# A change to a kernel

A Trainium2 kernel in raw Bass. Each change is traced through the code before it is run; then its result is given, and at the end why.

## The inputs

From the reference program:

~~~python
D_MODEL = 1024
BATCH = 1
SEQ = 512
DEPTH = 2
DEC_BATCH = 8
DEC_SEQ = 8
PAST_LEN = 256
PAGE_SIZE = 128
POOL_WIDTH = D_MODEL // 4
POOL_WINDOWS = (2, 4, 8, 16)
POOL_GROUP_W = POOL_WIDTH // len(POOL_WINDOWS)
POOL_KEEP = max(POOL_WINDOWS) - 1
GMLP_WIDTH = D_MODEL // 4
GMLP_GROUPS = 4
GMLP_GROUP_W = GMLP_WIDTH // GMLP_GROUPS
CHUNK = 128
N_HEADS = 8
HEAD_DIM = 64
N_KV_HEADS = 2
GQA = N_HEADS // N_KV_HEADS
NSA_WIDTH = N_HEADS * HEAD_DIM
ROT_DIM = HEAD_DIM // 4
ROPE_THETA = 500000.0
CMP_LEN = 32
CMP_STRIDE = 16
CMP_HIDDEN = 2 * HEAD_DIM
SEL_LEN = 64
SEL_TOPN = 16
WINDOW = 512
Q_BLOCK = 128
N_EXPERTS = 16
N_EXPERT_GROUPS = 4
EXPERTS_PER_GROUP = N_EXPERTS // N_EXPERT_GROUPS
TOP_K = 2
D_EXPERT = D_MODEL // 4
DN_ALPHA = (2 * DEPTH) ** 0.25
DN_BETA = (8 * DEPTH) ** -0.25
LN_EPS = 1e-5
NEG_INF = -1e30
FORCE = 1e9
IN_SPLITS = (POOL_WIDTH, GMLP_WIDTH, GMLP_WIDTH, NSA_WIDTH, 6 * N_KV_HEADS * HEAD_DIM, 3 * N_HEADS, 3 * D_MODEL)
~~~

The reference program's inputs, by name, type and shape:

~~~text
x_prompt: float32 [1, 512, 1024]
x_sample: float32 [8, 8, 1024]
cache_cmp_kv: float32 [2, 20, 128, 2, 2, 64]
cache_sel_kv: float32 [2, 20, 128, 2, 2, 64]
state_win_kv: float32 [2, 8, 256, 2, 2, 64]
state_pool: float32 [2, 8, 15, 256]
page_table: int32 [8, 2]
w_in: float32 [2, 1024, 5144]
pool_w: float32 [2, 4, 64, 64]
pool_scale: float32 [2, 256]
gmlp_ln_g: float32 [2, 256]
gmlp_ln_b: float32 [2, 256]
gmlp_ws: float32 [2, 4, 128, 128]
gmlp_bs: float32 [2, 4, 128]
cmp_pe: float32 [2, 2, 32, 64]
cmp_w1: float32 [2, 2, 2048, 128]
cmp_b1: float32 [2, 2, 128]
cmp_w2: float32 [2, 2, 128, 64]
w_branch_pool: float32 [2, 256, 1024]
w_branch_gmlp: float32 [2, 256, 1024]
w_branch_nsa: float32 [2, 512, 1024]
w_out: float32 [2, 1024, 1024]
ln1_g: float32 [2, 1024]
ln1_b: float32 [2, 1024]
ln2_g: float32 [2, 1024]
ln2_b: float32 [2, 1024]
w_router: float32 [1024, 16]
b_router: float32 [16]
w_gate: float32 [2, 16, 1024, 256]
w_up: float32 [2, 16, 1024, 256]
w_down: float32 [2, 16, 256, 1024]
~~~

## The kernel

This version passes the check below. Parts that the changes do not touch are left out, as marked.

~~~python
from contextlib import ExitStack
import numpy as np
import concourse.bass as bass
from concourse import mybir
F32 = mybir.dt.float32
I32 = mybir.dt.int32
ALU = mybir.AluOpType
ACT = mybir.ActivationFunctionType
AX = mybir.AxisListType
D, SEQ, L = 1024, 512, 2
B, TS, PAST, PAGE = 8, 8, 256, 128
NS = B * TS
TOK = SEQ + NS
KT_D = D // 128
NT = SEQ // 128
TILES = [128] * NT + [NS]
NTT = len(TILES)
WIN = (2, 4, 8, 16)
KEEP = 15
HD, NH, NKV, GQA = 64, 8, 2, 4
# ... lines 21 to 31 left out
NG = XC // CS
NB = NG - 2
UW = NG
MAXCH = 24
SLOTS = MAXCH * 128
# ... lines 37 to 87 left out
        sb, sr = np.arange(B * KEEP) // KEEP, np.arange(B * KEEP) % KEEP - KEEP
        bst.append((sb[:, None] == kb[None]) & (sr[:, None] > kt[None] - w))
        bst[-1] = bst[-1] / float(w)
        same = kb[:, None] == kb[None]
# ... lines 92 to 114 left out
class Steps:
    def __init__(self, eng, sem):
        self.eng, self.sem, self.n = eng, sem, 0
    def after(self, ins):
        self.n += 1
        ins.then_inc(self.sem, 1)
        self.eng.wait_ge(self.sem, self.n)
class Ctx:
    pass
def build(nc, io):
    with ExitStack() as ctx:
        k = Ctx()
        k.nc, k.io = nc, io
        def sb(name, shape, dt=F32):
            return ctx.enter_context(nc.sbuf_tensor(name, shape, dt))
        k.sems = []
        def sem(name):
            s = ctx.enter_context(nc.semaphore(name))
            k.sems.append(s)
            return s
        k.sem = sem
# ... lines 136 to 138 left out
        k.xT = sb("xT", [128, KT_D, TOK])
        k.oT = sb("oT", [128, KT_D, TOK])
        k.pt = sb("page_ids", [1, B * PAST // PAGE], I32)
        k.tokid = sb("tokid", [128, NTT], I32)
        k.zero = sb("zero", [128, SLOTS // 128], I32)
        k.zrow = sb("zero_row", [128, 256])
        k.mk = sb("mask16", [128, 5 * 128], mybir.dt.bfloat16)
        k.wr = sb("w_router", [128, KT_D, E])
        k.br = sb("b_router", [128, E])
        k.ps = ctx.enter_context(nc.psum_tensor("ps", [128, 8, 512], F32))
        k.ident = k.c["ident"]
        first_in, k.rows_cleared = sem("first_inputs_in"), sem("expert_rows_cleared")
        k.const_in, k.x_in = sem("constants_in"), sem("x_in")
        k.sems.clear()
        dve_s, act_s, pool_s = sem("dve_step"), sem("act_step"), sem("pool_step")
        k.dve, k.act, k.pool = Steps(nc.vector, dve_s), Steps(nc.scalar, act_s), Steps(nc.gpsimd, pool_s)
        prologue(k, first_in)
        nc.all_engine_barrier(sems_to_clear=range(pool_s.num, pool_s.num + 1))
        k.pool.n = 0
        with nc.Fori(0, L) as layer:
            k.layer = layer
            with ExitStack() as phase:
                def sp(name, shape, dt=F32):
                    return phase.enter_context(nc.sbuf_tensor(name, shape, dt))
                k.z = sp("z", [128, NTT, TM])
# ... lines 164 to 172 stand in the diff
                k.gsr = sp("gates_by_row", [128, 2, NKV, 3])
                with ExitStack() as early:
                    def se(name, shape, dt=F32):
                        return early.enter_context(nc.sbuf_tensor(name, shape, dt))
                    k.XT = se("XT", [128, 2, XC])
# ... lines 178 to 189 left out
def prologue(k, first_in):
    nc, io = k.nc, k.io
    with nc.Block() as block:
        @block.sync
        def _(sp):
            sp.dma_start(k.pt[:, :], io["page_table"]).then_inc(first_in, 16)
            sp.dma_start(k.xT[:, :, :], io["x0T"]).then_inc(first_in, 16)
            sp.dma_start(k.tokid[:, :], io["tokid"]).then_inc(first_in, 16)
            sp.dma_start(k.wr[:, :, :], io["w_router"].rearrange("(k p) e -> p k e", p=128)).then_inc(first_in, 16)
            sp.dma_start(k.br[:, :], io["br"]).then_inc(first_in, 16)
            sp.dma_start(k.const[:, :], io["consts"]).then_inc(k.const_in, 16)
            sp.dma_start(k.x[:, 0:NT, :], io["xp"].rearrange("(i p) d -> p i d", p=128)).then_inc(k.x_in, 16)
            sp.dma_start(k.x[0:NS, NT, :], io["xs"]).then_inc(k.x_in, 16)
            sp.wait_ge(first_in, 16 * 5)
        @block.gpsimd
        def _(pool):
            pool.memset(k.zero[:, :], 0)
            k.pool.after(pool.memset(k.zrow[:, :], 0.0))
        @block.scalar
        def _(act):
            act.wait_ge(k.pool.sem, 1)
            act.wait_ge(k.x_in, 32)
            src = k.zrow[:, :].unsqueeze(1).broadcast_to([128, SLOTS // 128 * 4, 256])
            act.dma_start(io["ys"].rearrange("(p c) (q e) -> p (c q) e", p=128, e=256), src).then_inc(k.rows_cleared, 16)
def project(k):
    nc, io, l, ps = k.nc, k.io, k.layer, k.ps
    sem = k.sem
    wtm_in = [sem(f"wtm_in{n}") for n in range(2)]
    wu_in, small_in, states_in = sem("wu_in"), sem("small_in"), sem("states_in")
    k.pages_in = sem("cmp_pages_in")
    z_done, z_out, u_done, u_out = sem("z_done"), sem("z_out"), sem("u_done"), sem("u_out")
    z_cleared = sem("z_cleared")
    roped, t_done, t_out = sem("roped"), sem("t_done"), sem("t_out")
    stat_ready, rstd_ready, vn_ready, gate_tanh = (sem("vstat_ready"), sem("vrstd_ready"), sem("vn_ready"),
                                                   sem("gate_tanh"))
    k.stored = sem("stored")
    k.n_stored = 0
# ... lines 227 to 233 stand in the diff
        block = ctx.enter_context(nc.Block())
        @block.sync
        def _(sp):
            for n in range(NCH):
# ... lines 238 to 242 left out
                if n == 0:
                    for j in range(B * PAST // PAGE):
                        page = sp.value_load(k.pt[0:1, j:j + 1], min_val=0, max_val=N_POOL - 1)
                        sp.dma_start(k.XT[:, :, SEQ + j * PAGE:SEQ + (j + 1) * PAGE],
                                     io["cmp_pages"][l, page]).then_inc(k.pages_in, 16)
                    for h in range(NKV):
                        sp.dma_start(k.XT[h * HD:(h + 1) * HD, :, XC - CL:XC], io["peT"][l]).then_inc(k.pages_in, 16)
                if n == 1:
                    sp.dma_start(k.small[:, :], io["small"][l]).then_inc(small_in, 16)
                    sp.dma_start(k.spool[0:B * KEEP, :], io["state_pool2"][l]).then_inc(small_in, 16)
            sp.dma_start(io["o_win_s"][l, :, 0:PAST - TS, :], io["state_win"][l, :, TS:PAST, :]).then_inc(k.stored, 16)
            sp.dma_start(io["o_pool_s"][l, :, 0:KEEP - TS, :], io["state_pool"][l, :, TS:KEEP, :]).then_inc(k.stored, 16)
            sp.wait_ge(roped, 2)
            for c, (op, os) in enumerate([("o_cmp_p", "o_cmp_s"), ("o_sel_p", "o_sel_s"), ("o_win_p", None)]):
                cols = slice(KV0 + 256 * c, KV0 + 256 * (c + 1))
                sp.dma_start(io[op][l].rearrange("(i p) c -> p i c", p=128), k.z[:, 0:NT, cols]).then_inc(k.stored, 16)
                if os:
                    sp.dma_start(io[os][l], k.z[0:NS, NT, cols]).then_inc(k.stored, 16)
                else:
                    for b in range(B):
                        sp.dma_start(io["o_win_s"][l, b, PAST - TS:PAST, :],
                                       k.z[b * TS:(b + 1) * TS, NT, cols]).then_inc(k.stored, 16)
            sp.wait_ge(z_out, NCH * NTT)
            sp.dma_start(io["o_pool_p"][l], k.z[128 - KEEP:128, NT - 1, A0:A0 + 256]).then_inc(k.stored, 16)
            for b in range(B):
                sp.dma_start(io["o_pool_s"][l, b, KEEP - TS:KEEP, :],
                               k.z[b * TS:(b + 1) * TS, NT, A0:A0 + 256]).then_inc(k.stored, 16)
            sp.wait_ge(vn_ready, 1)
            sp.dma_start(io["o_gmlp_s"][l], k.vn[0:NS, NT, :]).then_inc(k.stored, 16)
# ... lines 272 to 277 stand in the diff
            pool.tensor_tensor(rs[:, :], rs[:, :], k.c["mhalf"], ALU.pow).then_inc(rstd_ready, 1)
        k.n_stored = 2 + 5 + B + 1 + B + 1
        @block.tensor
        def _(pe):
# ... lines 282 to 295 left out
            for m in range(2):
                for kk in range(KT_D):
                    pe.matmul(ps[:, 4 + m, :], wu[:, kk, m * 128:(m + 1) * 128], k.xT[:, kk, 0:SEQ],
                              start=(kk == 0), stop=(kk == KT_D - 1))
                for kk in range(KT_D):
                    last = pe.matmul(ps[:, 6 + m, 0:NS], wu[:, kk, m * 128:(m + 1) * 128], k.xT[:, kk, SEQ:TOK],
# ... lines 302 to 308 left out
            for u in range(4 + 4):
                if u == 4:
                    pe.wait_ge(roped, 2)
                for i in range(NT):
                    if u < 4:
                        src = k.z[:, i, Q0 + u * 128:Q0 + (u + 1) * 128]
                    else:
                        col = KV0 + (256, 512, 0, 128)[u - 4]
                        src = k.z[:, i, col:col + 128]
                    last = pe.transpose(ps[:, u, i * 128:(i + 1) * 128], src, k.ident)
                last.then_inc(t_done, 1)
            pe.wait_ge(t_out, 2)
            for u in range(4):
                src = k.z[0:NS, NT, Q0 + u * 128:Q0 + (u + 1) * 128]
                last = pe.transpose(ps[:, 0, u * NS:(u + 1) * NS], src, k.ident[0:NS, 0:NS])
            last.then_inc(t_done, 1)
            for u in range(2):
                col = KV0 + 256 * (u + 1)
                last = pe.transpose(ps[:, 1, u * NS:(u + 1) * NS], k.z[0:NS, NT, col:col + 128], k.ident[0:NS, 0:NS])
            last.then_inc(t_done, 1)
        @block.scalar
        def _(act):
            act.wait_ge(z_cleared, 1)
            def z_copy(n):
                for i, rows in enumerate(TILES):
                    j = n * NTT + i
                    act.wait_ge(z_done, j + 1)
                    act.copy(k.z[0:rows, i, n * CW:(n + 1) * CW], ps[0:rows, j % 4, 0:CW]).then_inc(z_out, 1)
            z_copy(0)
            z_copy(1)
            z_copy(2)
            for m in range(2):
                act.wait_ge(u_done, m + 1)
                act.copy(k.uT[:, m, 0:SEQ], ps[:, 4 + m, :])
                act.copy(k.uT[:, m, SEQ:TOK], ps[:, 6 + m, 0:NS]).then_inc(u_out, 1)
            z_copy(3)
            act.wait_ge(z_out, NCH * NTT)
            act.activation(k.gates[:, :, :], k.z[:, :, G0:G0 + 24], ACT.Tanh, scale=0.5).then_inc(gate_tanh, 1)
            for u in range(8):
# ... lines 348 to 361 stand in the diff
                def half(o):
                    return k.z[:, :, base:base + n * HD].rearrange("p i (h d) -> p i h d", d=HD)[:, :, :, o:o + 8]
                cos = k.c["cos"].rearrange("p (i d) -> p i d", i=NTT).unsqueeze(2).broadcast_to([128, NTT, n, 8])
                sin = k.c["sin"].rearrange("p (i d) -> p i d", i=NTT).unsqueeze(2).broadcast_to([128, NTT, n, 8])
                t = [rt[:, a, 0:NTT * n * 8].rearrange("p (i h d) -> p i h d", i=NTT, h=n) for a in range(4)]
# ... lines 367 to 369 left out
                k.dve.after(dve.tensor_tensor(t[3], half(0), sin, ALU.mult))
# ... lines 371 to 374 left out
            rope(Q0, NH, HD).then_inc(roped, 1)
            dve.wait_ge(roped, 1)
            dve.wait_ge(z_out, 3 * NTT)
            for c in range(3):
                last = rope(KV0 + 256 * c, NKV, HD)
                if c < 2:
                    k.dve.after(last)
# ... lines 382 to 385 left out
            k.dve.after(last)
# ... lines 387 to 393 left out
            k.dve.after(last)
            dve.wait_ge(small_in, 32)
            k.dve.after(dve.tensor_tensor(k.vn[:, :, :], k.vn[:, :, :],
                                          k.s["vg"].unsqueeze(1).broadcast_to([128, NTT, 256]), ALU.mult))
            dve.tensor_tensor(k.vn[:, :, :], k.vn[:, :, :],
                              k.s["vb"].unsqueeze(1).broadcast_to([128, NTT, 256]), ALU.add).then_inc(vn_ready, 1)
            dve.wait_ge(gate_tanh, 1)
            dve.tensor_scalar(k.gates[:, :, :], k.gates[:, :, :], 0.5, 0.5, ALU.mult, ALU.add)
def mixers(k):
    nc, io, l, ps, c = k.nc, k.io, k.layer, k.ps, k.c
    sem = k.sem
# ... lines 405 to 407 left out
    u_done, u1_out, x_ready, th_ready, hid_ready = (sem("cmp_u_done"), sem("cmp_u1_out"), sem("cmp_x_ready"),
                                                    sem("cmp_tanh_ready"), sem("cmp_hid_ready"))
    gr_done, kc_done = sem("gate_rows_done"), sem("kc_done")
    with ExitStack() as ctx:
# ... lines 412 to 418 stand in the diff
        bias = sb("cmp_bias", [128, 4])
        spare = k.oT[:, 4:8, :].rearrange("p a t -> p (a t)")
        xh, th, hid = (spare[:, n * 4 * NB:(n + 1) * 4 * NB].rearrange("p (n m) -> p n m", n=4) for n in range(3))
        hrep = sb("hrep", [128, NKV, 4, 32])
        gt = sb("gate_tmp", [128, 2, NKV, 3, 4])
        block = ctx.enter_context(nc.Block())
        BANK = [[0, 1], [3, 4]]
        @block.sync
        def _(sp):
            for h in range(NKV):
                sp.dma_start(w1[h * HD:(h + 1) * HD, :, :, :], io["w1"][l]).then_inc(w1_in, 16)
        @block.tensor
        def _(pe):
            for g in range(4):
                p, half = g // 2, slice(64 * (g % 2), 64 * (g % 2) + 64)
                col = slice(A0 + 64 * g, A0 + 64 * g + 64)
# ... lines 435 to 441 left out
                pe.matmul(out, k.spool[0:B * KEEP, 64 * g:64 * g + 64], c["bst"][0:B * KEEP, g * 64:g * 64 + 64],
                          start=True, stop=False)
                last = pe.matmul(out, k.z[0:NS, NT, col], c["bnew"][0:NS, g * 64:g * 64 + 64], start=False, stop=True)
# ... lines 445 to 466 left out
            pe.wait_ge(k.pages_in, 16 * (B * PAST // PAGE + NKV))
            for kv in range(2):
                for a in range(2):
                    for r in range(CS):
                        for h in range(NKV):
                            hs = slice(h * HD, (h + 1) * HD)
                            last = pe.matmul(ps[:, BANK[h][kv], a * UW:(a + 1) * UW], w1[hs, kv, a * CS + r, :],
                                             k.XT[hs, kv, r:XC:CS], start=(r == 0), stop=(r == CS - 1))
                last.then_inc(u_done, 1)
            pe.wait_ge(hid_ready, 1)
            for h in range(NKV):
                pe.matmul(ps[h * HD:(h + 1) * HD, 5, 0:NB], k.s["w2"][:, 0:64], hid[:, h, :], start=True, stop=True)
            pe.wait_ge(hid_ready, 2)
            for h in range(NKV):
                pe.matmul(ps[:, 7, h * HD:(h + 1) * HD], hrep[:, h, :, :].rearrange("p i c -> p (i c)"),
                          k.s["w2"][:, 64:128], start=True, stop=True)
                last = pe.matmul(ps[:, 7, 128 + h * HD:192 + h * HD], hid[:, 2 + h, 32:NB], k.s["w2"][:, 64:128],
                                 start=True, stop=True)
            last.then_inc(kc_done, 1)
        @block.scalar
        def _(act):
            for n in range(4):
                kv, h = n // 2, n % 2
                act.wait_ge(u_done, kv + 1)
                act.copy(u1[:, n, :], ps[:, BANK[h][kv], UW:2 * UW]).then_inc(u1_out, 1)
# ... lines 492 to 498 stand in the diff
            s = k.s
            dve.tensor_tensor(wmT[:, :, :], s["wsT"].rearrange("p (g t) -> p g t", g=4),
                              c["gm"].unsqueeze(1).broadcast_to([128, 4, 128]), ALU.mult)
            dve.tensor_tensor(wmsT[0:NS, :, :].rearrange("p g (b t) -> p g b t", b=B),
                              s["wss"][0:NS].rearrange("p (g t) -> p g t", g=4).unsqueeze(2).broadcast_to([NS, 4, B, TS]),
                              c["gms"][0:NS].rearrange("p (b t) -> p b t", b=B).unsqueeze(1).broadcast_to([NS, 4, B, TS]),
# ... lines 505 to 510 left out
            dve.tensor_copy(dT[:, :, 0:SEQ], ps[:, 0:2, :])
            dve.tensor_copy(dT[:, :, SEQ:TOK], ps[:, 2, 0:128].rearrange("p (a t) -> p a t", a=2)).then_inc(d_out, 1)
            dve.wait_ge(mix_done, 1)
            bs = s["bsT"].rearrange("p (a t) -> p a t", a=2)
            for p in range(2):
                dve.tensor_tensor(k.oT[:, 2 + p, 0:SEQ].rearrange("p (i t) -> p i t", i=NT),
                                  ps[:, 3 + p, :].rearrange("p (i t) -> p i t", i=NT),
                                  bs[:, p, :].unsqueeze(1).broadcast_to([128, NT, 128]), ALU.add)
            for p in range(2):
                last = dve.tensor_tensor(k.oT[:, 2 + p, SEQ:TOK].rearrange("p (b t) -> p b t", b=B),
                                         ps[:, 5, 64 * p:64 * p + 64].rearrange("p (b t) -> p b t", b=B),
                                         bs[:, p, 0:TS].unsqueeze(1).broadcast_to([128, B, TS]), ALU.add)
            last.then_inc(mix_out, 1)
            dve.wait_ge(mix_out, 1)
            dve.tensor_tensor(k.oT[:, 2:4, :], k.oT[:, 2:4, :], k.uT[:, :, :], ALU.mult)
# ... lines 526 to 554 left out
            dve.tensor_copy(hrep[:, :, :, :], hid[:, 2:4, 0:32].unsqueeze(2).broadcast_to([128, NKV, 4, 32])).then_inc(hid_ready, 1)
            dve.wait_ge(kc_done, 1)
            dve.tensor_scalar(k.vcs[:, :, :], ps[:, 7, 128:256].rearrange("p (h d) -> p h d", h=2), 0.5, None, ALU.mult)
            for h in range(NKV):
                dve.scalar_tensor_tensor(k.vblk[:, h, :, :],
                                         ps[:, 7, h * HD:(h + 1) * HD].unsqueeze(1).broadcast_to([128, 4, HD]), 0.5,
                                         c["blk"].unsqueeze(2).broadcast_to([128, 4, HD]), ALU.mult, ALU.mult)
def attention(k):
    nc, io, l, ps, c = k.nc, k.io, k.layer, k.ps, k.c
    sem = k.sem
    LAG_T, LAG_V = 2, 3
    units = []
    for t in range(NT):
        units.append(("cmp", t, 0, 0, 0))
        units += [("kv", t, kvh, i, br) for kvh in range(NKV) for i in range(GQA) for br in range(2)]
    for g in range(2):
        for kvh in range(NKV):
            units.append(("scmp", g, kvh, 0, 0))
            units += [("skv", g, kvh, 0, br) for br in range(2)]
# ... lines 574 to 577 left out
        return n % 2 == 1
    def copied(eng, n):
        if on_act(n):
            eng.wait_ge(pt_by_act, len([m for m in range(n + 1) if on_act(m)]))
        else:
            eng.wait_ge(pt_by_dve, len([m for m in range(n + 1) if not on_act(m)]))
# ... lines 584 to 590 stand in the diff
            return ctx.enter_context(nc.sbuf_tensor(name, shape, F32))
        sel = sb("sel_pages", [128, B, 2, 256])
        win = sb("win_rows", [128, B, 2, 256])
        P = sb("probs", [128, 3, 512])
# ... lines 595 to 603 left out
        block = ctx.enter_context(nc.Block())
        past = (sel, win)
        def vcol(br, kvh):
            return slice(KV0 + 256 * (br + 1) + 128 + kvh * HD, KV0 + 256 * (br + 1) + 128 + (kvh + 1) * HD)
        @block.sync
        def _(sp):
            for j in range(B * PAST // PAGE):
                page = sp.value_load(k.pt[0:1, j:j + 1], min_val=0, max_val=N_POOL - 1)
                sp.dma_start(sel[:, j // 2, j % 2, :], io["sel_pages"][l, page]).then_inc(sel_in, 16)
            sp.dma_start(win[:, :, :, :], io["win_rows"][l]).then_inc(win_in, 16)
        @block.tensor
# ... lines 615 to 621 stand in the diff
                    lo, hi, m = {"kv": (t * 128, (t + 1) * 128, 128), "scmp": (0, 128, 256 + 128 * t),
                                 "skv": (256, 320, 512 + 64 * t)}[kind]
# ... lines 624 to 653 stand in the diff
                bank = 3 + n % 2
                if kind == "cmp":
                    pe.wait_ge(pm_ready, t + 1)
                pe.wait_ge(p_ready, n + 1)
# ... lines 658 to 660 left out
                for a in range(w):
                    last = pe.transpose(ps[:, bank, a * 128:(a + 1) * 128], P[:, n % 3, a * 128:(a + 1) * 128], k.ident)
                if kind == "skv":
                    last = pe.transpose(ps[0:64, bank, 256:384], P[:, n % 3, 256:320], k.ident)
                last.then_inc(pt_done, 1)
            def values(n):
                kind, t, kvh, i, br = units[n]
# ... lines 668 to 671 left out
                if kind == "cmp":
                    for h in range(NKV):
                        last = pe.matmul(ps[:, 5, h * 256:(h + 1) * 256], pt[:, h * 128:(h + 1) * 128],
                                         k.vblk[:, h, :, :].rearrange("p i d -> p (i d)"), start=True, stop=True)
                elif kind == "kv":
                    out = ps[:, 6 + br, (kvh * 4 + i) * HD:(kvh * 4 + i + 1) * HD]
                    for a in range(t + 1):
                        last = pe.matmul(out, pt[:, a * 128:(a + 1) * 128], k.z[:, a, vcol(br, kvh)],
# ... lines 680 to 708 left out
        def copy_probs(eng, copy, n, done):
            kind, t, kvh, i, br = units[n]
# ... lines 711 to 719 left out
        def _(act):
            def probs(n):
                kind, t, kvh, i, br = units[n]
                act.wait_ge(masked, n + 1)
                if n >= 3:
                    act.wait_ge(pt_done, n - 2)
                if kind == "cmp":
                    act.activation(P[:, n % 3, 0:256], sc[:, :], ACT.Exp).then_inc(p_ready, 1)
                    return
                w = {"kv": (t + 1) * 128, "scmp": 128, "skv": 320}[kind]
                g = group[n] % 2
                if kind == "kv":
                    d = den[:, g, br + 1, kvh * 4 + i:kvh * 4 + i + 1]
                else:
                    d = den[:, g, (0 if kind == "scmp" else br + 1), kvh:kvh + 1]
                act.activation(P[:, n % 3, 0:w], ps[:, n % 3, 0:w], ACT.Exp, bias=mx[:, n % 3:n % 3 + 1],
                               accum_out=d).then_inc(p_ready, 1)
            for n in range(NU + 2):
                if n < NU:
                    probs(n)
                if n >= 2 and on_act(n - 2):
                    copy_probs(act, act.copy, n - 2, pt_by_act)
            for i in range(GQA):
                act.wait_ge(ot_done, i + 1)
                act.copy(k.oT[:, 4 + i, 0:SEQ], ps[:, i, :])
        @block.vector
        def _(dve):
            step = k.dve.after
            def mask(n):
                kind, t, kvh, i, br = units[n]
# ... lines 750 to 769 left out
            def finish(gr):
                dve.wait_ge(av_done, last_of[gr] + 1)
                dve.wait_ge(p_ready, last_of[gr] + 1)
                if gr < NT:
                    n, gates = 8, k.gates[:, gr, :].rearrange("p (h c) -> p c h", c=3)
                    dst = otm[:, gr, :].rearrange("p (i h d) -> p h i d", i=4, h=2)
                else:
                    n, gates = 2, k.gsr[:, gr - NT, :, :].rearrange("p h c -> p c h")
                    dst = osm[:, gr - NT, :]
# ... lines 779 to 791 left out
                dve.tensor_tensor(dst, a[0], a[2], ALU.add).then_inc(o_out, 1)
# ... lines 793 to 800 left out
            dve.wait_ge(ot_done, GQA + 1)
            src = ps[:, 4, 0:256].rearrange("p (b i t) -> p b i t", b=B, i=4)
            for i in range(GQA):
                dve.tensor_copy(k.oT[:, 4 + i, SEQ:TOK].rearrange("p (b t) -> p b t", b=B), src[:, :, i, :])
class Norm:
    def __init__(self, k, name, row, eps, ctx):
        self.k, self.eps = k, eps
        sem = k.sem
        self.summed, self.rstd_ready = sem(name + "_stats"), sem(name + "_rstd")
        self.scaled, self.ready = sem(name + "_scaled"), sem(name + "_ready")
        self.t_done, self.t_out, self.vec_in = sem(name + "_t_done"), sem(name + "_t_out"), sem(name + "_vec_in")
# ... lines 812 to 817 left out
    def load(self, eng):
        src = self.k.io["ln"][self.k.layer, self.row:self.row + 2, :].unsqueeze(0).broadcast_to([128, 2, D])
        eng.dma_start(self.vec[:, :, :], src).then_inc(self.vec_in, 16)
# ... lines 821 to 832 left out
    def scale(self, dve, i):
# ... lines 834 to 845 left out
    def transposes(self, pe, i):
        k, rows = self.k, TILES[i]
        pe.wait_ge(self.ready, i + 1)
        if i:
            pe.wait_ge(self.t_out, i)
# ... lines 851 to 854 left out
    def copies(self, act, i):
# ... lines 856 to 860 left out
        last.then_inc(self.t_out, 1)
def merge(k):
    nc, io, l, ps = k.nc, k.io, k.layer, k.ps
    sem = k.sem
# ... lines 865 to 869 left out
    with ExitStack() as ctx:
        def sb(name, shape):
            return ctx.enter_context(nc.sbuf_tensor(name, shape, F32))
# ... lines 873 to 878 left out
        block = ctx.enter_context(nc.Block())
# ... lines 880 to 882 left out
        def _(sp):
            for m in range(KT_D):
                if m >= RING:
                    sp.wait_ge(gb_done, 3 * (m - RING + 1))
                sp.dma_start(wm[:, m % RING, :], io["wm"][l, m]).then_inc(wm_in[m % RING], 16)
                if m == RING:
                    sp.dma_start(wo[:, :, :], io["wo"][l]).then_inc(wo_in, 16)
            norm.load(sp)
            for i, rows in enumerate(TILES):
                sp.wait_ge(norm.ready, i + 1)
                sp.dma_start(io["x1"][i * 128:i * 128 + rows, :], k.x[0:rows, i, :]).then_inc(x1_stored, 16)
        @block.tensor
        def _(pe):
# ... lines 896 to 933 left out
        def _(act):
            for u in range(NU):
                base = 3 * (u % 2)
                act.wait_ge(gb_done, u + 1)
                if u >= 2:
                    act.wait_ge(b_out, u - 1)
                act.activation(tg[:, u % 2, 0:SEQ], ps[:, base, :], ACT.Tanh, scale=0.5)
                act.activation(tg[:, u % 2, SEQ:TOK], ps[:, base + 2, 0:NS], ACT.Tanh, scale=0.5).then_inc(g_ready, 1)
            for i in range(NTT):
                norm.copies(act, i)
        @block.vector
        def _(dve):
            for u in range(NU):
                m, b, base = u // 3, u % 3, 3 * (u % 2)
                dve.wait_ge(g_ready, u + 1)
                dst = mT[:, m, :] if b == 0 else part[:, :]
# ... lines 950 to 961 left out
            dve.wait_ge(k.x_in, 32)
# ... lines 963 to 975 left out
        def _(pool):
            for i in range(NTT + 1):
                if i < NTT:
                    norm.rstd(pool, i)
                if i:
                    norm.shift(pool, i - 1)
def experts(k):
    nc, io, l, ps, c = k.nc, k.io, k.layer, k.ps, k.c
    sem = k.sem
# ... lines 985 to 989 left out
    idx_in, x_in = [sem("idx_in_a"), sem("idx_in_b")], [sem("rows_in_a"), sem("rows_in_b")]
# ... lines 991 to 999 left out
    with ExitStack() as outer:
        def so(name, shape, dt=F32):
            return outer.enter_context(nc.sbuf_tensor(name, shape, dt))
# ... lines 1003 to 1006 left out
        with ExitStack() as ctx:
            def sb(name, shape, dt=F32):
                return ctx.enter_context(nc.sbuf_tensor(name, shape, dt))
# ... lines 1010 to 1012 left out
            both = sb("both", S3)
# ... lines 1014 to 1028 left out
            block = ctx.enter_context(nc.Block())
# ... lines 1030 to 1034 left out
            def _(sp):
                norm.load(sp)
                with sp.Fori(0, pairs(sp)) as p:
                    e = [sp.value_load(plan[0:1, bass.ds(2 * p + a, 1)], min_val=0, max_val=E - 1) for a in range(2)]
                    for a in range(2):
                        sp.wait_ge(gu_done, 2 * p + a + 1)
                        sp.dma_start(gu[a][:, :], io["we"][l, e[a], :, 0:4096]).then_inc(gu_in[a], 16)
                    sp.wait_ge(table_in, 16 * 2 * NTT)
                    for a in range(2):
                        sp.wait_ge(xt_done, 2 * p + 1)
                        sp.dma_start(idx[a][:, :], io["slot_token"][bass.ds((2 * p + a) * 128, 128), :]).then_inc(idx_in[a], 16)
                    for a in range(2):
                        sp.wait_ge(dn_done[a], p + 1)
                        sp.dma_start(dw[a][:, :], io["we"][l, e[a], :, 4096:6144]).then_inc(dw_in[a], 16)
            @block.tensor
            def _(pe):
# ... lines 1051 to 1066 left out
                for s in (xt_done, dn_done[0], dn_done[1]):
                    pe.sem_inc(s, 1)
                pe.sem_inc(gu_done, 2)
                with pe.Fori(0, pairs(pe)) as p:
                    for a in range(2):
                        pe.wait_ge(x_in[a], 16 * p + 16)
# ... lines 1073 to 1099 left out
            @block.scalar
            def _(act):
                act.wait_ge(lg_done, 1)
                act.wait_ge(ex_clear, 1)
                act.activation(ex[:, 0:NT, :], ps[:, 0, 0:NT * E].rearrange("p (i e) -> p i e", i=NT), ACT.Exp, scale=-1.0)
                act.activation(ex[0:NS, NT, :], ps[0:NS, 0, NT * E:NTT * E], ACT.Exp, scale=-1.0).then_inc(ex_ready, 1)
                act.sem_inc(y_act, 1)
                for s in y_stored:
                    act.sem_inc(s, 16)
                with act.Fori(0, pairs(act)) as p:
                    for a in range(2):
                        act.wait_ge(xt_done, 2 * p + a + 2)
                        act.copy(xgT[a][:, 0:4, :], ps[:, XB[a], :].rearrange("p (a t) -> p a t", a=4)).then_inc(xt_act, 1)
                    for a in range(2):
                        act.wait_ge(gu_done, 2 * p + a + 3)
                        act.activation(tgt[a][:, :], ps[:, GB[a], 0:FE], ACT.Tanh, scale=0.5).then_inc(tanh_ready, 1)
                    for a in range(2):
                        act.wait_ge(dn_done[a], p + 2)
                        act.wait_ge(y_stored[a], 16 * p + 16)
                        act.copy(y[a][:, 0:512], ps[:, YB[a], :]).then_inc(y_act, 1)
                        act.wait_ge(y_act, 2 * p + a + 2)
                        act.wait_ge(y_dve, 2 * p + a + 2)
                        act.wait_ge(k.rows_cleared, 16)
                        act.dma_start(io["ys"][bass.ds((2 * p + a) * 128, 128), :], y[a][:, :]).then_inc(y_stored[a], 16)
            @block.gpsimd
            def _(pool):
                pool.dma_start(io["slot_token"].rearrange("(p c) o -> p (c o)", p=128), k.zero[:, :]).then_inc(table_zeroed, 16)
                pool.wait_ge(table_zeroed, 16)
                pool.wait_ge(plan_ready, 1)
                for a in range(2):
                    for i, rows in enumerate(TILES):
                        pool.indirect_dma_start(io["slot_token"], bass.IndirectOffsetOnAxis(slot[0:rows, a, i:i + 1], 0),
                                                k.tokid[0:rows, i:i + 1], None).then_inc(table_in, 16)
                pool.wait_ge(table_in, 16 * 2 * NTT)
                pool.wait_ge(k.x1_stored, 16 * NTT)
                n = pairs(pool)
                with pool.Fori(0, n) as p:
                    for a in range(2):
                        pool.wait_ge(idx_in[a], 16)
                        pool.sem_clear(idx_in[a])
                        pool.indirect_dma_start(xg[a][:, :], None, io["x1"], bass.IndirectOffsetOnAxis(idx[a][:, 0:1], 0)
                                                ).then_inc(x_in[a], 16)
            @block.vector
            def _(dve):
                step = k.dve.after
# ... lines 1145 to 1149 left out
                step(dve.tensor_tensor(score[:, :, :], aff[:, :, :], k.br[:, :].unsqueeze(1).broadcast_to(S3), ALU.add))
# ... lines 1151 to 1213 left out
                dve.sem_inc(y_dve, 1)
# ... lines 1215 to 1231 left out
        with ExitStack() as ctx:
            yg = ctx.enter_context(nc.sbuf_tensor("y_rows", [128, 2, 2, D], F32))
            tmp = ctx.enter_context(nc.sbuf_tensor("y_sum", [128, D], F32))
            block = ctx.enter_context(nc.Block())
            @block.gpsimd
            def _(pool):
                pool.wait_ge(all_stored, 1)
                def gather(i):
                    rows = TILES[i]
                    if i >= 2:
                        pool.wait_ge(y_used, i - 1)
                    for a in range(2):
                        pool.indirect_dma_start(yg[0:rows, i % 2, a, :], None, io["ys"],
                                                bass.IndirectOffsetOnAxis(slot[0:rows, a, i:i + 1], 0)).then_inc(yg_in[i % 2], 16)
                gather(0)
                gather(1)
                for i in range(NTT + 1):
                    if i < NTT:
                        norm.rstd(pool, i)
                    if i:
                        norm.shift(pool, i - 1)
                    if i + 2 < NTT:
                        gather(i + 2)
                n = pool.value_load(plan[0:1, 32:33], min_val=1, max_val=MAXCH // 2)
                for a in range(2):
                    pool.wait_ge(x_in[a], 16 * n)
                pool.wait_ge(yg_in[0], 32 * 3)
                pool.wait_ge(yg_in[1], 32 * 2)
                pool.wait_ge(k.stored, 16 * k.n_stored)
            @block.vector
            def _(dve):
                for i in range(NTT + 1):
                    if i < NTT:
                        rows = TILES[i]
                        x, t = k.x[0:rows, i, :], tmp[0:rows, :]
                        dve.wait_ge(yg_in[i % 2], 32 * (i // 2 + 1))
                        k.dve.after(dve.tensor_scalar(t, yg[0:rows, i % 2, 1, :], wt[0:rows, 1, i:i + 1], None, ALU.mult))
                        dve.scalar_tensor_tensor(t, yg[0:rows, i % 2, 0, :], wt[0:rows, 0, i:i + 1], t,
                                                 ALU.mult, ALU.add).then_inc(y_used, 1)
                        dve.wait_ge(y_used, i + 1)
                        k.dve.after(dve.scalar_tensor_tensor(x, x, ALPHA, t, ALU.mult, ALU.add))
                        norm.stats(dve, i)
                    if i:
                        norm.scale(dve, i - 1)
            @block.tensor
            def _(pe):
                for i in range(NTT):
                    norm.transposes(pe, i)
            @block.scalar
            def _(act):
                for i in range(NTT):
                    norm.copies(act, i)
            @block.sync
            def _(sp):
                n = sp.value_load(plan[0:1, 32:33], min_val=1, max_val=MAXCH // 2)
                for a in range(2):
                    sp.wait_ge(y_stored[a], 16 * n + 16)
                sp.sem_inc(all_stored, 1)
                for i, rows in enumerate(TILES):
                    sp.wait_ge(norm.ready, i + 1)
                    out = io["y_p"][i * 128:(i + 1) * 128, :] if i < NT else io["y_s"]
                    sp.dma_start(out, k.x[0:rows, i, :]).then_inc(x_stored, 16)
                sp.wait_ge(x_stored, 16 * NTT)
                sp.wait_ge(k.stored, 16 * k.n_stored)
def layouts(inp):
# ... lines 1297 to 1319 left out
    br = np.concatenate([a["w_branch_pool"].reshape(L, 2, 128, D), a["w_branch_gmlp"].reshape(L, 2, 128, D), heads], 1)
    br = br.reshape(L, 8, 128, KT_D, 128).transpose(0, 3, 2, 1, 4).reshape(L, KT_D, 128, 1024)
# ... lines 1322 to 1363 left out
def kernel(**inputs):
# ... lines 1365 to 1368 left out
    io = {n: nc.dram_tensor("in_" + n, v.shape, mybir.dt.from_np(v.dtype), kind="ExternalInput").ap() for n, v in arrays.items()}
    for n, shape in _OUTS:
        io[n] = nc.dram_tensor("out_" + n, shape, F32, kind="ExternalOutput").ap()
    io["x1"] = nc.dram_tensor("x1_rows", (TOK, D), F32).ap()
    io["ys"] = nc.dram_tensor("expert_rows", (SLOTS, D), F32).ap()
    io["slot_token"] = nc.dram_tensor("slot_token", (SLOTS, 1), I32).ap()
# ... lines 1375 to 1383 left out
~~~

## The check

Each version is built for the chip and then run in the instruction-level simulator with its race detector on. The run must end, and the outputs must be finite and agree with the reference within bounds. A version can fail by a data race, a semaphore race, a deadlock, NaN or inf, wrong values, a read of memory that it has not written, or a refusal by the build. The simulator fills memory that was never written with NaN and refuses most reads of bytes that still belong to an earlier tile. The race detector takes semaphore waits and drains, with what follows from them, as order. Queue order serves between TensorE's matmuls and transposes, except in the row-tile case below; on another engine it does not order a compute instruction's write after an earlier compute instruction's read, whatever the distance. It also counts as data races, when nothing orders them, two engines on one PSUM bank and 32-partition quadrant, reads included; two matmuls from different row tiles of one tiling mode into one bank and quadrant; and two Pool instructions in which different Q7 cores both read or both write the same 16 partitions, the cores being counted from each operand's start partition. A wait on an engine's compute instruction covers its earlier compute instructions. Most reads of SBUF or PSUM bytes last written under another tensor's name are refused, padding included.

## Change 1, to the kernel above

~~~diff
--- before.py
+++ after.py
@@ -164,9 +164,11 @@
                 k.uT = sp("uT", [128, 2, TOK])
                 k.vn = sp("vn", [128, NTT, 256])
                 k.qT = sp("qT", [128, GQA, SEQ])
-                k.qsT = sp("qsT", [128, B, GQA, TS])
-                k.KT = sp("KT", [128, 2, TOK])
-                k.kcT = sp("kcT", [128, NB])
+                k.qsT = sp("qsT", [128, NKV, B, GQA, TS])
+                k.KT = sp("KT", [128, 2, NKV, SEQ])
+                k.KTs = sp("KT_sample", [128, 2, NS])
+                k.kcT = sp("kcT", [128, NKV, 32])
+                k.kcsT = sp("kcT_sample", [128, NB - 32])
                 k.vblk = sp("vblk", [128, NKV, GQA, HD])
                 k.vcs = sp("vcs", [128, NKV, HD])
                 k.gates = sp("gates", [128, NTT, 24])
@@ -227,7 +229,7 @@
     with ExitStack() as ctx:
         wtm = ctx.enter_context(nc.sbuf_tensor("wtm", [128, 2, KT_D, CW], F32))
         wu = ctx.enter_context(nc.sbuf_tensor("wu", [128, KT_D, 256], F32))
-        rt = ctx.enter_context(nc.sbuf_tensor("rope_tmp", [128, 4, NTT * 8 * 8], F32))
+        rt = k.oT[:, 0:3, :].rearrange("p a t -> p (a t)")[:, 0:4 * NTT * 64].rearrange("p (a n) -> p a n", a=4)
         st = ctx.enter_context(nc.sbuf_tensor("v_stats", [128, NTT, 6], F32))
         mv = ctx.enter_context(nc.sbuf_tensor("v_mv", [128, NTT, 2], F32))
         rs = ctx.enter_context(nc.sbuf_tensor("v_rstd", [128, NTT], F32))
@@ -272,6 +274,11 @@
         @block.gpsimd
         def _(pool):
             pool.memset(k.z[64:128, NT, :], 0.0).then_inc(z_cleared, 1)
+            for h in range(NKV):
+                other = slice((1 - h) * HD, (2 - h) * HD)
+                pool.memset(k.KT[other, :, h, :], 0.0)
+                pool.memset(k.kcT[other, h, :], 0.0)
+                pool.memset(k.qsT[other, h, :, :, :], 0.0)
             pool.wait_ge(k.const_in, 16)
             pool.wait_ge(stat_ready, 1)
             k.pool.after(pool.tensor_scalar(rs[:, :], mv[:, :, 1], EPS, None, ALU.add))
@@ -348,14 +355,21 @@
                 act.wait_ge(t_done, u + 1)
                 if u < 4:
                     act.activation(k.qT[:, u, :], ps[:, u, :], ACT.Copy, scale=HD ** -0.5).then_inc(t_out, 1)
+                elif u < 6:
+                    for h in range(NKV):
+                        hs = slice(h * HD, (h + 1) * HD)
+                        last = act.copy(k.KT[hs, u - 4, h, :], ps[hs, u, :])
+                    last.then_inc(t_out, 1)
                 else:
-                    dst = (k.KT[:, 0, 0:SEQ], k.KT[:, 1, 0:SEQ], k.XT[:, 0, 0:SEQ], k.XT[:, 1, 0:SEQ])[u - 4]
-                    act.copy(dst, ps[:, u, :]).then_inc(t_out, 1)
+                    act.copy(k.XT[:, u - 6, 0:SEQ], ps[:, u, :]).then_inc(t_out, 1)
             act.wait_ge(t_done, 9)
-            act.activation(k.qsT[:, :, :, :].rearrange("p b i t -> p i b t"),
-                           ps[:, 0, 0:4 * NS].rearrange("p (i b t) -> p i b t", i=4, b=B), ACT.Copy, scale=HD ** -0.5)
+            for h in range(NKV):
+                hs = slice(h * HD, (h + 1) * HD)
+                for i in range(GQA):
+                    act.activation(k.qsT[hs, h, :, i, :], ps[hs, 0, i * NS:(i + 1) * NS].rearrange("p (b t) -> p b t", b=B),
+                                   ACT.Copy, scale=HD ** -0.5)
             act.wait_ge(t_done, 10)
-            act.copy(k.KT[:, :, SEQ:TOK], ps[:, 1, 0:2 * NS].rearrange("p (u t) -> p u t", u=2))
+            act.copy(k.KTs[:, :, :], ps[:, 1, 0:2 * NS].rearrange("p (u t) -> p u t", u=2))
         @block.vector
         def _(dve):
             def rope(base, n, step):
@@ -412,7 +426,7 @@
         def sb(name, shape):
             return ctx.enter_context(nc.sbuf_tensor(name, shape, F32))
         w1 = sb("w1", [128, 2, CL, HID])
-        dT = sb("dT", [128, 2, TOK])
+        dT = k.oT[:, 0:2, :]
         wmT = sb("wmT", [128, 4, 128])
         wmsT = sb("wmsT", [128, 4, NS])
         u1 = sb("u1", [128, 4, UW])
@@ -492,7 +506,10 @@
             act.wait_ge(x_ready, 1)
             act.activation(th[:, :, :], hid[:, :, :], ACT.Tanh, scale=0.7978845608028654).then_inc(th_ready, 1)
             act.wait_ge(kc_done, 1)
-            act.activation(k.kcT[:, :], ps[:, 5, 0:NB], ACT.Copy, scale=0.5)
+            for h in range(NKV):
+                hs = slice(h * HD, (h + 1) * HD)
+                act.activation(k.kcT[hs, h, :], ps[hs, 5, 0:32], ACT.Copy, scale=0.5)
+            act.activation(k.kcsT[:, :], ps[:, 5, 32:NB], ACT.Copy, scale=0.5)
         @block.vector
         def _(dve):
             step = k.dve.after
@@ -584,7 +601,6 @@
     sel_in, win_in = sem("sel_pages_in"), sem("win_rows_in")
     s_done, masked, p_ready, pm_ready = sem("score_done"), sem("score_masked"), sem("prob_ready"), sem("cmp_prob_ready")
     pt_done, pt_by_act, pt_by_dve, av_done = sem("pt_done"), sem("pt_by_act"), sem("pt_by_dve"), sem("av_done")
-    first_half = sem("cmp_first_half")
     o_out, ot_done = sem("o_out"), sem("ot_done")
     with ExitStack() as ctx:
         def sb(name, shape):
@@ -615,7 +631,7 @@
         def _(pe):
             def scores(n):
                 kind, t, kvh, i, br = units[n]
-                bank, hs = n % 3, slice(kvh * HD, (kvh + 1) * HD)
+                bank = n % 3
                 if n >= 3:
                     pe.wait_ge(p_ready, n - 2)
                 if kind != "cmp":
@@ -624,30 +640,27 @@
                     pe.matmul(ps[:, bank, lo:hi], k.mk[:, 0:128], k.mk[:, m:m + hi - lo], start=True,
                               stop=False, skip_group_check=True)
                 if kind == "cmp":
-                    for h in range(NH):
-                        if h == GQA:
-                            last.then_inc(first_half, 1)
-                            pe.wait_ge(first_half, t + 1)
-                        hh = slice(h // 4 * HD, (h // 4 + 1) * HD)
-                        last = pe.matmul(ps[:, bank, 32 * h:32 * h + 32], k.qT[hh, h % 4, t * 128:(t + 1) * 128],
-                                         k.kcT[hh, 0:32], start=True, stop=True)
+                    out = ps[:, bank, 0:256].rearrange("p (h i c) -> p i h c", h=NKV, i=GQA)
+                    for i in range(GQA):
+                        last = pe.matmul(out[:, i, :, :], k.qT[:, i, t * 128:(t + 1) * 128], k.kcT[:, :, :],
+                                         start=True, stop=True)
                 elif kind == "kv":
-                    last = pe.matmul(ps[:, bank, 0:(t + 1) * 128], k.qT[hs, i, t * 128:(t + 1) * 128],
-                                     k.KT[hs, br, 0:(t + 1) * 128], start=False, stop=True,
+                    last = pe.matmul(ps[:, bank, 0:(t + 1) * 128], k.qT[:, i, t * 128:(t + 1) * 128],
+                                     k.KT[:, br, kvh, 0:(t + 1) * 128], start=False, stop=True,
                                      skip_group_check=True)
                 elif kind == "scmp":
-                    q = k.qsT[hs, 4 * t:4 * t + 4, :, :].rearrange("p b i t -> p (b i t)")
-                    last = pe.matmul(ps[:, bank, 0:128], q, k.kcT[hs, 32:NB], start=False, stop=True,
+                    q = k.qsT[:, kvh, 4 * t:4 * t + 4, :, :].rearrange("p b i t -> p (b i t)")
+                    last = pe.matmul(ps[:, bank, 0:128], q, k.kcsT[:, :], start=False, stop=True,
                                      skip_group_check=True)
                 else:
                     pe.wait_ge((sel_in, win_in)[br], 16 * (B * PAST // PAGE, 1)[br])
-                    q = k.qsT[hs, 4 * t:4 * t + 4, :, :].rearrange("p b i t -> p (b i t)")
-                    pe.matmul(ps[:, bank, 256:320], q, k.KT[hs, br, SEQ:TOK], start=False, stop=True,
+                    q = k.qsT[:, kvh, 4 * t:4 * t + 4, :, :].rearrange("p b i t -> p (b i t)")
+                    pe.matmul(ps[:, bank, 256:320], q, k.KTs[:, br, :], start=False, stop=True,
                               skip_group_check=True)
                     for b in range(4):
-                        q = k.qsT[hs, 4 * t + b, :, :].rearrange("p i t -> p (i t)")
+                        q = k.qsT[:, kvh, 4 * t + b, :, :].rearrange("p i t -> p (i t)")
                         last = pe.matmul(ps[32 * b:32 * b + 32, bank, 0:256].rearrange("p (a t) -> p a t", a=2), q,
-                                         past[br][hs, 4 * t + b, :, 0:128], start=True, stop=True)
+                                         past[br][:, 4 * t + b, :, 0:128], start=True, stop=True)
                 last.then_inc(s_done, 1)
             def transposes(n):
                 kind, t, kvh, i, br = units[n]
~~~

### Trace

1. The diff, hunk by hunk.
- Hunk 1: `qsT` becomes [128,2,8,4,8], `KT` [128,2,2,512], `kcT` [128,2,32]; `KTs` [128,2,64] and `kcsT` [128,NB-32] are new.
- Hunk 2: `rt` becomes a view of `k.oT[:, 0:3, :]`.
- Hunk 3: six new Pool memsets on `KT`, `kcT`, `qsT`, with no increment and no wait.
- Hunk 4: ScalarE copies banks 4 and 5 into `KT` by partition half, banks 6 and 7 into `XT`, bank 0 into `qsT` in 8 pieces, bank 1 into `KTs`; semaphores `t_done`, `t_out`.
- Hunk 5: `dT` becomes the view `k.oT[:, 0:2, :]`.
- Hunk 6: bank 5 goes to `kcT` by half and to `kcsT`.
- Hunk 7: `first_half` is removed.
- Hunks 8 and 9: score matmuls contract over 128 partitions, banks `n % 3`.

2. Shape of `rt`. TOK = 576, so three rows hold 1728 floats; 4·5·64 = 1280 are taken, 320 per `a`. The query rope needs `NTT * n * 8` = 5·8·8 = 320. It fits. Among the printed lines of `project`, only VectorE touches `oT`, and `t[3]` is written under `k.dve.after`. The name stays `oT`. Blocks are separated as before, so layer 1's rope follows layer 0's `merge`.

3. The six memsets against each other. For h = 0, `other` = 64:128; for h = 1, 0:64. The free offsets differ by `h`, so no byte is written twice.

4. Do different Q7 cores write the same 16 partitions? The check counts cores from each operand's start partition. The queue holds `pool.memset(k.z[64:128, NT, :], 0.0).then_inc(z_cleared, 1)`, three memsets starting at 64, then three starting at 0. A write starting at 64 maps partitions 64-79 to core 0, up to 112-127 on core 3; all four such writes agree. The writes starting at 0 cover 0-63 with cores 0-3, disjoint from 64-127. Among the memsets no 16-partition group has two cores.

5. The next Pool neighbour is `k.pool.after(pool.tensor_scalar(rs[:, :], mv[:, :, 1], EPS, None, ALU.add))`. It writes `rs` on partitions 0-127 from start 0, so partitions 64-79 are written by core 4, while the memsets of h = 0 wrote partitions 64-79 with core 0. Different cores write the same 16 partitions. The waits that lie between them are `pool.wait_ge(k.const_in, 16)` and `pool.wait_ge(stat_ready, 1)`.

6. Does `stat_ready` order them? For the old `z` memset it can: `act.wait_ge(z_cleared, 1)` precedes every `z_copy`, `z_out` follows, VectorE waits `dve.wait_ge(z_out, 3 * NTT)` and then produces the statistics (the increment of `stat_ready` is among the lines left out). So the old memset reaches the `tensor_scalar` through a chain of semaphores. The new memsets are issued after the instruction that increments `z_cleared`; a wait on it covers earlier Pool instructions, not later ones. No new memset increments anything. `stat_ready` comes from VectorE, which waits on no Pool signal issued after the memsets before it. The Trainium skill, "GPSIMD Engine Reference", states that consecutive Pool instructions are no barrier between Q7 cores, and asks for a wait on the producer's completion where a Pool instruction reads partitions that a different core wrote in the preceding one. The memset of `k.KT[64:128, :, 0, :]` and the write of `rs` are therefore unordered, with cores 0-3 against cores 4-7 on partitions 64-127. By the rule as the check words it, this is a data race. The rule names partitions, not bytes; here the tensors differ, which leaves some doubt.

7. Memsets against ScalarE. `act.copy(k.KT[hs, u - 4, h, :], ps[hs, u, :])` writes partitions 0:64 for h = 0, where Pool wrote 64:128; for h = 1 the reverse. The same holds for `qsT` and `kcT`. Bytes are disjoint. The first readers are in `attention`, two blocks later, and the `pow` with `.then_inc(rstd_ready, 1)` comes after the memsets on the Pool queue.

8. `t_out` still rises once per u, to 8; for u = 4, 5 `last.then_inc(t_out, 1)` sits on the second copy. `pe.wait_ge(t_out, 2)` guards banks 0 and 1 as before. The 8 reads of bank 0 after `t_done` 9 cover columns 0:256 while TensorE writes bank 1. Shapes are [64,8,8] on both sides; start partitions 0 and 64 match.

9. The alias `dT`. `dve.tensor_copy(dT[:, :, 0:SEQ], ps[:, 0:2, :])` writes `oT` rows 0-1, TensorE reads them after `d_out`, and the pool output returns to `oT`. The matmuls that read `dT` and the line that writes the pool result are left out. The printed writers touch rows 2:4 and `spare` rows 4:8, disjoint from 0:2.

10. `kcT` and `kcsT` are read from bank 5 after `act.wait_ge(kc_done, 1)`; VectorE reads bank 7 at that time. `kcsT` feeds a 128-column output, consistent with the old `kcT[hs, 32:NB]`. All bytes of `kcT` are written: one half by Pool, one by ScalarE.

11. Values. For `cmp`, `qT[:, i]` holds kv head 0 on partitions 0:64 and head 1 on 64:128; `kcT[:, h]` is zero off its half, so column block (h, i) gets the old product. `out[:, i]` lands at h·128 + i·32, equal to the old `32 * h` with head 4h + i: i = 0 writes 0:32 and 128:160, i = 3 writes 96:128 and 224:256. Each is a single `start=True, stop=True` group; clearing bits leaves data, per the Trainium skill, "PSUM — Partial Sum Buffer". For `kv`, the zeros sit in `KT`; for `scmp` and `skv`, in `qsT`. `sel` and `win` are loaded on all 128 partitions.

12. Removal of `first_half`. It separated row tiles 0:64 and 64:128 in one bank. All score matmuls now use 128 rows, so queue order serves. The four `skv` column tiles write separate quadrants.

13. Space. `KT` grows from 4608 to 8192 bytes, `KTs` adds 512, `qsT` 1024, `kcT` with `kcsT` about 128: roughly +5.2 KiB. `project` saves 5120 bytes and `mixers` 4608. The total cannot be formed from the printed lines.

14. Weighing. Values, shapes and PSUM use close. The one printed fault is step 6: memsets starting at partition 64, with no increment, followed by a Pool write from partition 0 over the same partitions, in layer 0's `project`, unordered on every schedule. The `dT` alias and space rest on unseen lines and rank below it. The forecast is a data race, with a pass as the alternative if the rule requires shared bytes.

Verdict before the run: it fails with a data race (chance of passing: 36 in 100).

### Result

The version failed with a data race.

~~~text
RaceCondition: Serialization hazard (Pool instruction with Q7 core 0 writing SBUF partitions 64-79 then Pool instruction with Q7 core 4 writing SBUF partitions 64-79): the earlier instruction is Pool instruction #10 and engine Pool is only synchronized with Pool instructions through #7 when the current instruction issues; two Q7 cores both reading, or both writing, the same 16 SBUF partitions at the same time can corrupt data and hang the Pool engine (seen on trn2 hardware). Make the Pool engine wait for the earlier instruction's completion before it issues the current one.
Earlier instruction:
I-539 :  PL Memset out=[dt.float32@qsT_set+32768:[[512, 64], [1, 256]]] mode=Const constant=0 
Current instruction:
I-545 :  PL TensorScalarPtr wait:S[vstat_ready]>=1 out=[dt.float32@v_rstd_set:[[5, 128], [1, 5]]] in=[dt.float32@v_mv_set+1:[[10, 128], [2, 5]], 0.00001] op0=AluOpType.add reverse0=False op1=AluOpType.bypass reverse1=False apply_transpose=False is_tensor_scalar_addr=False is_scalar_tensor_tensor=False is_tensor_tensor_scan=False negate_second_output=False  update:S[pool_step]++1
~~~

## Trying a fix

Steps 5 and 6 found it: #10 is the h = 0 memset of `qsT` (offset 32768 = 64·512), the current instruction is the `rs` write, and #7 is likely the `z` memset. A repair can complete the memsets before that write issues; `k.pool.after` supplies the wait.

~~~diff
--- before.py
+++ after.py
@@ -279,5 +279,6 @@
                 pool.memset(k.KT[other, :, h, :], 0.0)
                 pool.memset(k.kcT[other, h, :], 0.0)
-                pool.memset(k.qsT[other, h, :, :, :], 0.0)
+                last = pool.memset(k.qsT[other, h, :, :, :], 0.0)
+            k.pool.after(last)
             pool.wait_ge(k.const_in, 16)
             pool.wait_ge(stat_ready, 1)
~~~

The wait on the last memset covers the five before it, so every write starting at partition 64 is complete before `rs` is written. The `pool_step` count rises by one; later steps use the running count, and its reset per layer is likely among the left-out lines. No engine holds back Pool there. What remains is the `dT` alias, whose readers are left out, and the space total, though the build got past allocation. Chance of passing: 84 in 100.

The patched version passed the check.

The pass confirms that one wait on the last memset orders all six before the write of `rs`; the patched version was not run on a chip. The patch cures the fault. It also waits for the h = 1 memsets, whose cores 0-3 agree with that write on partitions 0-63, and gives up only that overlap. The naming of the `z` memset needs no guess: the printed queue has the `z`, `KT`, `kcT` and `qsT` memsets in a row, so counting back from #10 gives #7 for `z`. The reset of `pool_step` per layer was a guess at left-out lines, and the patch rests on it.

## Why change 1 failed

The rule comes from the check and the message: different Q7 cores writing the same 16 partitions need a completion wait, even when the tensors differ. Before the change, the `z` memset also started at partition 64; `z_cleared` protected it, likely through `z_out` to `stat_ready`. The message reports corruption and hangs on trn2 hardware; this kernel was not run on a chip.

The trace in hindsight. Steps 5 and 6 decided it. Step 6 named the `KT` memset, while the message names the `qsT` memset of the same h = 0 group. The result settles the doubt of steps 6 and 14: shared bytes are not required. Step 6 rested on the left-out increment of `stat_ready`, step 9 on left-out readers of `dT`, step 13 on an unformed total. The patched version keeps the `dT` alias and the new shapes and passes, so neither the alias nor the space was a fault for this check. The growth in step 13 sums to 5248 bytes, which is about 5.1 KiB and not 5.2; nothing turned on it.

To carry over. When Pool instructions are added, count the Q7 cores from each operand's start partition, for the added ones and for the Pool instructions before and after them. Where two different cores both read or both write the same 16 partitions, check that the later instruction issues only after a wait, direct or through other engines, or an explicit drain of Pool, that covers the earlier one's completion. A wait on an increment issued before that earlier instruction does not cover it.
